# A change to a kernel

A Trainium2 kernel in raw Bass. Each change is traced through the code before it is run; then its result is given, and at the end why.

## The inputs

From the reference program:

~~~python
D_MODEL = 1024
BATCH = 1
SEQ = 128
DEPTH = 2
DEC_BATCH = 1
DEC_SEQ = 128
PAST_LEN = 128
F32 = jnp.float32
GRID_W = 64
HEAD_DIM = 64
HEADS_PER_GROUP = D_MODEL // (4 * HEAD_DIM)
MIX_WIDTH = 4 * HEADS_PER_GROUP * HEAD_DIM
WIN_HEADS = HEADS_PER_GROUP
WIN_KV_HEADS = WIN_HEADS // 2
WINDOW = 128
BLOCK = 128
DIFF_HEADS = HEADS_PER_GROUP
DIFF_HALF = HEAD_DIM // 2
MLA_HEADS = HEADS_PER_GROUP
MLA_Q_RANK = 3 * D_MODEL // 16
MLA_KV_RANK = D_MODEL // 8
MLA_NOPE = HEAD_DIM
MLA_ROPE = HEAD_DIM // 2
MLA_VDIM = HEAD_DIM
NA_HEADS = HEADS_PER_GROUP
NA_ROWS = 8
NA_COLS = 16
D_FF = ((8 * D_MODEL // 3 + 127) // 128) * 128
N_EXPERTS = 8
TOP_K = 2
D_FF_EXPERT = 7 * D_MODEL // 2
ROPE_THETA = 10000.0
EPS = 1e-6
NEG_INF = -1e30
DENSE_KEY_LIMIT = 2048
Q_BLOCK = 128
IN_WIDTH = sum(IN_SIZES)
kernel_name = 'hybrid_diffusion_parallel_heads_step'
~~~

The reference program's inputs, by name, type and shape:

~~~text
x_prompt: float32 [1, 128, 1024]
x_sample: float32 [1, 128, 1024]
cache_win_k: float32 [1, 2, 2, 128, 64]
cache_win_v: float32 [1, 2, 2, 128, 64]
cache_diff_k: float32 [1, 2, 4, 128, 64]
cache_diff_v: float32 [1, 2, 4, 128, 64]
cache_mla_ckv: float32 [1, 2, 128, 128]
cache_mla_kpe: float32 [1, 2, 128, 32]
cache_na_k: float32 [1, 2, 4, 128, 64]
cache_na_v: float32 [1, 2, 4, 128, 64]
c: float32 [1, 1024]
c_ctx: float32 [1024]
w_ada: float32 [2, 1024, 6144]
b_ada: float32 [2, 6144]
norm_mix_pre: float32 [2, 1024]
norm_mix_post: float32 [2, 1024]
norm_ffn_pre: float32 [2, 1024]
norm_ffn_post: float32 [2, 1024]
w_in: float32 [2, 1024, 2400]
w_o: float32 [2, 1024, 1024]
win_sink: float32 [2, 4]
diff_lq1: float32 [2, 32]
diff_lk1: float32 [2, 32]
diff_lq2: float32 [2, 32]
diff_lk2: float32 [2, 32]
diff_subln: float32 [2, 64]
mla_q_norm: float32 [2, 192]
mla_kv_norm: float32 [2, 128]
mla_wuq: float32 [2, 192, 384]
mla_wukv: float32 [2, 128, 512]
na_rpb: float32 [2, 4, 15, 31]
ffn_w_gate: float32 [1, 1024, 2816]
ffn_w_up: float32 [1, 1024, 2816]
ffn_w_down: float32 [1, 2816, 1024]
moe_router: float32 [1, 1024, 8]
moe_w_gate: float32 [1, 8, 1024, 3584]
moe_w_up: float32 [1, 8, 1024, 3584]
moe_w_down: float32 [1, 8, 3584, 1024]
~~~

## The kernel

This version passes the check below. Parts that the changes do not touch are left out, as marked.

~~~python
import math
from contextlib import ExitStack
import numpy as np
import concourse.bass as bass
from concourse import mybir
F32 = mybir.dt.float32
F32R = mybir.dt.float32r
I32 = mybir.dt.int32
ALU = mybir.AluOpType
ACT = mybir.ActivationFunctionType
AX = mybir.AxisListType.X
P = 128
D = 1024
# ... lines 14 to 22 left out
NE = 8
# ... lines 24 to 32 left out
CAP = P
QA, KA, VA, QB, KB, VB, CQ, CKV, KPE, QD, KD, VD = 0, 256, 384, 512, 768, 1024, 1280, 1472, 1600, 1632, 1888, 2144
C_ID, C_UP, C_ONE, C_IOTA, C_ANTI, C_MASK = 0, 128, 256, 384, 512, 640
# ... lines 36 to 67 left out
        for half, pos in ((0, i // GRID_W), (1, i % GRID_W)):
# ... lines 69 to 78 left out
def stream():
    units = []
    ffn = [("ffn", 0, n) for n in range(3 * NFF)]
    def ada(l, *ns):
        return [("ada", l, n) for n in ns]
    for l in range(DEPTH):
        win = [("win", l, n) for n in range(2 * NWIN)]
        wo = [("wo", l, n) for n in range(4)]
        if l == 0:
# ... lines 88 to 99 stand in the diff
SPLIT = [u for u in STREAM if u[0] != "ada"]
AT = {u: r for r, u in enumerate(STREAM)}
FFN_U = SPLIT.index(("ffn", 0, 0))
# ... lines 103 to 109 stand in the diff
    if c < 9:
# ... lines 111 to 129 left out
def wo_u(l, j):
    return SPLIT.index(("wo", l, 0)) + 2 * j
# ... lines 132 to 139 left out
def program(nc, ins, outs):
# ... lines 141 to 144 left out
    with ExitStack() as ctx:
# ... lines 146 to 164 left out
        x_hi = sb("x_hi", [P, 2, D], F32R)
        probs_all = nc.alloc_sbuf_tensor_at("probs", [P, 2, 2, 4, 256], F32, offset=x_hi_at)
        x_lo = sb("x_lo", [P, 2, D], F32R)
# ... lines 168 to 185 left out
        pos = sb("pos", [P, 2, 2, NE + 1])
        comb = sb("comb", [P, 2, NE + 1])
        flag = sb("flag", [P, 1], I32)
# ... lines 189 to 209 left out
        acc = [region[:, 6144 + D * s:6144 + D * (s + 1)] for s in range(2)]
# ... lines 211 to 226 left out
        ps = ctx.enter_context(nc.psum_tensor("ps", [P, 8, 512], F32))
# ... lines 228 to 240 left out
        ada_used, row_evac, mod_ready = sem("ada_unit_used"), sem("row_evac"), sem("mod_ready")
        win_mm0, y_mm0 = sem("win_s0_done"), sem("y_s0_done")
        nsq, nrs, nxn, nT, nhi, nlo = (sem(n) for n in ("norm_sq", "norm_rstd", "norm_rows", "norm_T", "norm_hi", "norm_lo"))
# ... lines 244 to 256 left out
        psq, prs, gb, gbs, x_upd = (sem(n) for n in ("post_sq", "post_rstd", "gate_bcast", "gate_bcast_sbuf", "x_updated"))
        f_sil, f_h, f_T, f_hi, f_lo = (sem(n) for n in ("ffn_silu", "ffn_h", "ffn_hT", "ffn_h_hi", "ffn_h_lo"))
        r_mm, r_rowT, r_row, r_diff, r_exp, r_pos, r_ready = (sem(n) for n in ("rt_logits", "rt_rows", "rt_rows_evac", "rt_diff", "rt_exp", "rt_pos", "rt_ready"))
        m_pick, m_gath, m_xhi, m_xlo, m_pw, m_bT, m_back = (sem(n) for n in ("moe_pick", "moe_gather", "moe_x_hi", "moe_x_lo", "moe_pick_w", "moe_back_T", "moe_back"))
        m_sil, m_h, m_T, m_hi, m_lo = (sem(n) for n in ("moe_silu", "moe_h", "moe_hT", "moe_h_hi", "moe_h_lo"))
# ... lines 262 to 343 left out
        def _(sp):
            def slot_free(r):
# ... lines 346 to 348 left out
                if before is None:
                    sp.wait_ge(lo_done, r - NRAW - MOE_R + MOE_U + 1)
                elif before[0] == "ada":
                    sp.wait_ge(ada_used, ada_end(*before[1:]))
                else:
                    sp.wait_ge(lo_done, SPLIT.index(before) + 1)
# ... lines 355 to 434 left out
            sp.wait_ge(r_ready, 1)
# ... lines 436 to 445 left out
        def _(pool):
            steps = [0]
            def link(i):
                steps[0] += 1
                i.then_inc(pool_step, 1)
                pool.wait_ge(pool_step, steps[0])
# ... lines 452 to 467 left out
            def post_half(l, s):
                o = 24 + 3 * (4 * l + s)
                pool.wait_ge(psq, sq_count(l, 0, s, 0))
                link(pool.tensor_scalar(stat[:, 120 + o // 3:121 + o // 3], stat[:, o:o + 1], D * EPS, None, ALU.add))
# ... lines 472 to 517 left out
            for l in range(DEPTH):
# ... lines 519 to 525 left out
                for s in range(2):
# ... lines 527 to 530 left out
                    link(pool.tensor_scalar(stat[:, o + 3:o + 4], stat[:, o + 1:o + 2], 1.0 / P, EPS, ALU.mult, ALU.add))
# ... lines 532 to 538 left out
                    rstd(stat[:, o + 8:o + 12], stat[:, o:o + 4], HD * EPS, drs)
# ... lines 540 to 545 stand in the diff
                    post_rstd(l, 0, s)
# ... lines 547 to 553 left out
            def rows_of_experts():
                pool.wait_ge(m_h, 1)
                for i in range(3):
                    pool.dma_start(y_dram[P * i:P * i + P, :], acc[i % 2]).then_inc(m_rows, 16)
                for s in range(2):
                    pool.wait_ge(r_row, s + 1)
                    pool.dma_start(h_dram[P * s:P * s + P, :], hrow[s]).then_inc(m_hrow, 16)
                pool.wait_ge(m_idx, 1)
                pool.wait_ge(m_hrow, 32)
# ... lines 563 to 569 stand in the diff
                            pool.wait_ge(m_rows, 48 + 16 * (e - 2))
                        pool.wait_ge(m_y0, e - 1)
                        pool.indirect_dma_start(y_dram, bass.IndirectOffsetOnAxis(ap=to_row[:, e - 2:e - 1], axis=0), y_row, None,
                                                compute_op=ALU.add).then_inc(m_rows, 16)
                pool.wait_ge(m_rows, 48 + 16 * (NE - 2))
                pool.wait_ge(m_y0, NE - 1)
                pool.indirect_dma_start(y_dram, bass.IndirectOffsetOnAxis(ap=to_row[:, NE - 2:NE - 1], axis=0), y_row, None,
                                        compute_op=ALU.add).then_inc(m_rows, 16)
                pool.wait_ge(m_rows, 48 + 16 * (NE - 1))
                for s in range(2):
                    pool.dma_start(acc[s], y_dram[P * s:P * s + P, :]).then_inc(m_sum, 16)
# ... lines 581 to 584 left out
        def _(act):
            split = [0]
            def hi(t, c):
# ... lines 588 to 592 left out
                act.activation(split_hi(c, slice(0, width(c))), raw[:, r % NRAW, 0:width(c)], ACT.Copy).then_inc(hi_done, 1)
            def split_to(end):
                for u in range(split[0], end):
                    hi(0, u)
                split[0] = max(split[0], end)
            steps = [0]
            def link(i):
                steps[0] += 1
                i.then_inc(act_step, 1)
                act.wait_ge(act_step, steps[0])
            act.wait_ge(in_c, 32)
            act.activation(rows_s, rows_c, ACT.Silu).then_inc(cond_silu, 1)
            def rows(l, k):
                m = SECTIONS.index((l, k))
                if m >= 2:
                    act.wait_ge(col_T, m - 1)
                act.wait_ge(ada_used, ada_end(l, 4 * k + 3))
                act.activation(mrow[:, m % 2, :], row_ps(m), ACT.Copy).then_inc(row_evac, 1)
# ... lines 611 to 623 left out
            def norm_h(l, which, s):
# ... lines 625 to 627 left out
                act.wait_ge(mod_ready, SECTIONS.index((l, 3 * which + (0 if which == 0 else 1))) + 1)
# ... lines 629 to 634 left out
            def norm_hi(l, which, s):
                q = 4 * l + 2 * which + s
                for h in range(2):
                    act.wait_ge(nh[h], q + 1)
                    act.activation(x_hi[:, s, 512 * h:512 * h + 512], h_of(l, which)[s][:, 512 * h:512 * h + 512],
                                   ACT.Copy).then_inc(nhi, 1)
# ... lines 641 to 665 left out
            def post_half(l, s, j):
                q = 4 * l + s
                n = sq_count(l, 0, s, j)
                y_done(l, 0, s, j)
                if n > 1:
                    act.wait_ge(psq, n - 1)
                act.activation(junk[:, 0:512], ps[:, 2 + 2 * s + j, :], ACT.Square,
                               accum_out=stat[:, 24 + 3 * q + j:25 + 3 * q + j]).then_inc(psq, 1)
# ... lines 674 to 682 left out
            def gate_rows(l, which, s, n, b):
                act.wait_ge(gb, 2 * (4 * l + 2 * which + s) + n + 1)
                act.activation(xn[:, s, 512 * n:512 * n + 512], ps[:, b, :], ACT.Copy).then_inc(gbs, 1)
            def ffn():
# ... lines 687 to 689 left out
                def h_round(f):
                    act.wait_ge(f_T, f + 1)
                    act.activation(h_hi[:, :], ps[:, 0, :], ACT.Copy).then_inc(f_hi, 1)
# ... lines 693 to 702 left out
                for f in range(NFF - 1):
                    block(0, FFN_U + 2 + 3 * f, f, begun=f == 0)
                    if f == 7:
                        rows(1, 1)
                split[0] = FFN_U + 2 + 3 * (NFF - 1)
                split_to(FFN_U + 3 * NFF)
                split_to(win_u(1, 0) + 1)
                rows(1, 0)
                h_round(NFF - 1)
                split_to(win_u(1, 0) + 2)
            def route():
                for s in range(2):
# ... lines 715 to 729 stand in the diff
                    act.wait_ge(used, gu_end)
                    act.activation(sil, ps[:, 6, :], ACT.Silu).then_inc(m_sil, 1)
                def h_round(n):
                    act.wait_ge(m_T, n + 1)
                    act.activation(h_hi[:, :], ps[:, 0, :], ACT.Copy).then_inc(m_hi, 1)
# ... lines 735 to 747 left out
                def back_copy(e):
# ... lines 749 to 752 left out
                    act.activation(back[:, :, :], ps[:, 1, 0:256].rearrange("p (s c) -> p s c", s=2), ACT.Copy).then_inc(m_back, 1)
                def expert(e, first, last=False):
# ... lines 755 to 782 left out
                    h_round(n0 + (NJ - 1))
# ... lines 784 to 789 stand in the diff
                if not p:
                    expert(NE - 1, False, last=True)
                y_round(NE - 1, last=True)
            for l in range(DEPTH):
# ... lines 794 to 823 left out
                for j in range(NWIN):
# ... lines 825 to 828 left out
                    for dst, src in proj_copies(0, j):
                        last = act.activation(dst, src, ACT.Copy)
                    last.then_inc(win_evac[0], 1)
                    if j == NWIN - 2:
                        c_sq(0)
                        act.activation(kp4[0].rearrange("p (h d) -> p h d", h=4),
                                       proj[0][:, KPE:KPE + 32].unsqueeze(1).to_broadcast([P, 4, 32]), ACT.Copy).then_inc(kp4_ready[0], 1)
                    split_to(min(win_u(l, j) + 4, win_u(l, NWIN)))
                for k in range(len(FIRST[0])):
# ... lines 838 to 845 stand in the diff
                    if i in (0, 2, 4, 6):
# ... lines 847 to 859 stand in the diff
                split_to(wo_u(l, 0) + 4)
                for n in range(2):
                    gate_rows(l, 0, 1, n, n)
                post_half(l, 1, 0)
                act.wait_ge(out_ctx[l], NOUT)
# ... lines 865 to 888 stand in the diff
            n = act.value_load(flag[0:1, 0:1], min_val=0, max_val=2 * P)
            with act.If(n > CAP):
# ... lines 891 to 895 left out
        def _(dve):
            steps, split = [0], [0]
            def link(i):
                steps[0] += 1
                i.then_inc(dve_step, 1)
                dve.wait_ge(dve_step, steps[0])
# ... lines 902 to 907 left out
            def split_to(end):
                for u in range(split[0], end):
                    lo(0, u)
                split[0] = max(split[0], end)
# ... lines 912 to 924 left out
            def section(l, k):
                sections[0] += 1
                assert SECTIONS[sections[0] - 1] == (l, k)
                dve.wait_ge(col_T, sections[0])
                src = col_ps(l, k).rearrange("p (t i s) -> p i t s", i=2, s=2)
                def col(v):
                    return v.rearrange("p (i t) -> p i t", i=2).unsqueeze(3).to_broadcast([P, 2, 4, 2])
                def two(v):
                    return v.rearrange("p (i t) s -> p i t s", i=2)
                if k % 3 == 0:
                    dve.tensor_tensor(two(mod[:, l, k, :, :]), src, col(bcol[:, l, k, :]), ALU.add).then_inc(mod_ready, 1)
                else:
                    link(dve.tensor_tensor(two(mtmp[:, :, :]), src, col(bcol[:, l, k, :]), ALU.add))
                    g = gcol[:, {1: 0, 2: 1, 4: 2, 5: 3}[k], l, :]
                    dve.scalar_tensor_tensor(out=mod[:, l, k, :, :], in0=mtmp[:, :, :], scalar=1.0 if k % 3 == 1 else 0.0,
                                             in1=b2(g, 2), op0=ALU.add, op1=ALU.mult).then_inc(mod_ready, 1)
                dve.wait_ge(mod_ready, sections[0])
# ... lines 942 to 950 left out
            def norm_lo(l, which, s):
                q = 4 * l + 2 * which + s
                for h in range(2):
                    n = slice(512 * h, 512 * h + 512)
                    dve.wait_ge(nhi, 2 * q + h + 1)
                    dve.tensor_sub(x_lo[:, s, n], h_of(l, which)[s][:, n], x_hi[:, s, n]).then_inc(nlo, 1)
# ... lines 957 to 970 left out
            def prep(l, k):
# ... lines 972 to 975 left out
                if step == "BM":
                    mask = cst[:, C_MASK:C_MASK + P].unsqueeze(1).to_broadcast([P, 4, P])
                    dve.tensor_tensor(bm.rearrange("p (h k) -> p h k", h=4), ps[:, b, :].rearrange("p (h k) -> p h k", h=4),
                                      mask, ALU.add).then_inc(prep_evac[1], 1)
# ... lines 980 to 998 left out
            def soft_pre(l, i):
# ... lines 1000 to 1003 left out
                mx, nb = sm[:, s, 0:4], sm[:, s, 4:8]
                if it == "D" and s == 1:
# ... lines 1006 to 1011 left out
                    dve.tensor_scalar(nb, mx, -1.0, None, ALU.mult).then_inc(sm_bias, 1)
                    return
                link(dve.tensor_reduce(mx, v, AX, ALU.max))
                if it != "A":
                    dve.tensor_scalar(nb, mx, -sc, None, ALU.mult).then_inc(sm_bias, 1)
# ... lines 1017 to 1019 left out
                dve.tensor_scalar(nb, sm[:, s, 24:28], -1.0, None, ALU.mult).then_inc(sm_bias, 1)
# ... lines 1021 to 1047 left out
            def soft_out(l, i):
# ... lines 1049 to 1051 left out
                if it not in ("B0", "B1"):
                    xo = xn[:, s, O_COL[it]:O_COL[it] + 256]
                    if it == "A":
                        dve.tensor_tensor(xo.rearrange("p (h d) -> p h d", h=4), out_view(s).rearrange("p (h d) -> p h d", h=4),
                                          b2(sm[:, s, 20:24], HD), ALU.mult).then_inc(o_evac, 1)
                    else:
                        dve.tensor_tensor(xo.rearrange("p (b a d) -> p a b d", b=2, a=2), out_view(s).rearrange("p (a b d) -> p a b d", a=2, b=2),
                                          sm[:, s, 20:24].rearrange("p (a b) -> p a b", a=2).unsqueeze(3).to_broadcast([P, 2, 2, HD]),
                                          ALU.mult).then_inc(o_evac, 1)
# ... lines 1061 to 1063 left out
                dve.tensor_tensor(ob, o, b2(sm[:, s, 20:24:2], HD), ALU.mult).then_inc(o_evac, 1)
                dve.wait_ge(o_evac, n)
                if it == "B1":
# ... lines 1067 to 1069 left out
                    dve.tensor_reduce(stat[:, st:st + 4], otmp[:, :].rearrange("p (h d) -> p h d", h=4), AX,
                                      ALU.add).then_inc(dsq, 1)
            def gated(l, which, s, j=None):
                q = 4 * l + 2 * which + s
                dve.wait_ge(psq, sq_count(l, which, s, j))
                dve.wait_ge(gbs, 2 * q + 2)
# ... lines 1076 to 1081 left out
            def residual(l, which, s):
                q = 4 * l + 2 * which + s
                dve.wait_ge(prs, q + 1)
                dve.scalar_tensor_tensor(out=x[:, s, :], in0=xn[:, s, :], scalar=stat[:, 26 + 3 * q:27 + 3 * q], in1=x[:, s, :],
                                         op0=ALU.mult, op1=ALU.add).then_inc(x_upd, 1)
# ... lines 1087 to 1112 left out
            def route():
                R = [rt[:, i, :].rearrange("p (s e) -> p s e", s=2) for i in range(8)]
                col = [rt[:, 11, 2 * i:2 * i + 2] for i in range(8)]
                logit, eq, sel1, sel2, rest, mask, wt, tmp = R
                m1, t, m2, dm, ex, g1, g2, mx = col
                rev = cst[:, C_REV8:C_REV8 + 8].unsqueeze(1).to_broadcast([P, 2, NE])
                def first_max(sel, v, m):
                    link(dve.tensor_reduce(m, v, AX, ALU.max))
                    link(dve.tensor_tensor(eq, v, b2(m, NE), ALU.is_equal))
                    link(dve.tensor_tensor(eq, eq, rev, ALU.mult))
                    link(dve.tensor_reduce(t, eq, AX, ALU.max))
                    link(dve.tensor_tensor(sel, eq, b2(t, NE), ALU.is_equal))
                dve.wait_ge(r_mm, 1)
                link(dve.tensor_copy(logit, ps[:, 2, 0:16].rearrange("p (s e) -> p s e", s=2)))
# ... lines 1127 to 1154 stand in the diff
                    dve.tensor_scalar(pick[:, s, :], iota, pos[:, 1, s, bass.ds(e, 1)], None, ALU.is_equal)
                    last = dve.tensor_scalar(pickw[:, s, :], iota, pos[:, 1, s, bass.ds(e, 1)], comb[:, s, bass.ds(e, 1)],
                                             ALU.is_equal, ALU.mult)
                last.then_inc(m_pick, 1)
            def picks_of(first, end):
                for e in range(first, end):
                    for s in range(2):
                        last = dve.tensor_scalar(pick_all[:, e, s, :], cst[:, C_IOTA:C_IOTA + P], pos[:, 0, s, e:e + 1], None, ALU.is_equal)
                return last
            def slot_tables():
# ... lines 1165 to 1168 left out
                dve.tensor_scalar(from_row[:, :], val[:, :, 1], 1.0, 0.0, ALU.subtract, ALU.max)
# ... lines 1170 to 1178 stand in the diff
                    dve.wait_ge(m_sil, n + 2)
                    dve.wait_ge(used, up_end)
                    dve.tensor_mul(hid, ps[:, 7, :], sil).then_inc(m_h, 1)
# ... lines 1182 to 1184 left out
                def y_rest(e):
                    dve.wait_ge(m_y0, e + (8 * p + 1))
                    dve.scalar_tensor_tensor(out=y_lo[:, :].rearrange("p (a b) -> p a b", a=2), in0=ps[:, 2:4, :],
                                             scalar=gate if p else gates_e[:, e:e + 1],
                                             in1=y_hi[:, :].rearrange("p (a b) -> p a b", a=2), op0=ALU.mult,
                                             op1=ALU.subtract).then_inc(m_y1, 1)
# ... lines 1191 to 1197 left out
                def expert(e, first, last=False):
# ... lines 1199 to 1207 left out
                    if first and not p:
                        dve.tensor_copy(slot_in[:, :, :, 0], comb[:, :, 0:NE])
                        dve.tensor_copy(slot_in[:, :, :, 1], cst[:, C_TOK:C_TOK + 2].unsqueeze(2).to_broadcast([P, 2, NE]))
                        picks_of(1, NE).then_inc(m_pick, 1)
                    lo(7 * e, b + 6)
                    if p:
# ... lines 1214 to 1220 stand in the diff
                    h_rest(n0)
# ... lines 1222 to 1234 left out
                    if not last:
# ... lines 1236 to 1244 stand in the diff
                if not p:
# ... lines 1246 to 1248 left out
            for l in range(DEPTH):
                lam_init = 0.8 - 0.6 * math.exp(-0.3 * l)
                if l == 0:
# ... lines 1252 to 1260 left out
                    for s in range(2):
                        dve.tensor_tensor(h[s][:, 0:4, :], h[s][:, 0:4, :], b2(mod[:, 0, 0, 0:4, s], P), ALU.add).then_inc(nh[0], 1)
# ... lines 1263 to 1314 left out
                link(dve.tensor_scalar(par[:, R_SUB:R_SUB + 64], par[:, R_SUB:R_SUB + 64], (1.0 - lam_init) * math.sqrt(HD), None, ALU.mult))
                soft_pre(l, 0)
                soft_pre(l, 1)
                for i in range(10):
# ... lines 1319 to 1321 left out
                    if i + 2 < 10:
# ... lines 1323 to 1330 stand in the diff
                        n = 2 * l + s
# ... lines 1332 to 1334 left out
                        link(dve.tensor_tensor(o4, o4, b2(stat[:, st:st + 4], HD), ALU.mult))
                        dve.tensor_tensor(o4, o4, par[:, R_SUB:R_SUB + 64].unsqueeze(1).to_broadcast([P, 4, HD]),
                                          ALU.mult).then_inc(o_ready, 1)
                    if i >= 6:
                        split_to(wo_u(l, 0) + {6: 1, 7: 1, 8: 2, 9: 3}[i])
                for s in range(2):
# ... lines 1341 to 1346 stand in the diff
                split_to(wo_u(l, 2) + 2 - l)
# ... lines 1348 to 1366 stand in the diff
            n = dve.value_load(flag[0:1, 0:1], min_val=0, max_val=2 * P)
            with dve.If(n > CAP):
# ... lines 1369 to 1372 left out
            for s in range(2):
                residual(1, 1, s)
        @block.tensor
        def _(pe):
# ... lines 1377 to 1408 left out
            def ada(l, n):
                r, h, m = AT["ada", l, n], n % 2, SECTIONS.index((l, n // 4))
                if n % 4 == 0:
                    same = [i for i in range(m) if row_bank(i) == row_bank(m)]
                    if same:
                        pe.wait_ge(row_evac, same[-1] + 1)
                        if row_bank(m) == 1:
                            pe.wait_ge(mod_ready, same[-1] + 1)
                pe.wait_ge(raw_in[r % NRAW], 16 * (r // NRAW + 1))
                for kt in range(4):
                    last = pe.matmul(row_ps(m)[CG * kt:CG * kt + CG, :], cond[:, 4 * h + kt, n // 2 % 2, :],
                                     raw[:, r % NRAW, 512 * kt:512 * kt + 512], start=n % 4 == 0, stop=n % 4 == 3)
                last.then_inc(ada_used, 1)
            def columns(l, k):
                m = SECTIONS.index((l, k))
                pe.wait_ge(row_evac, m + 1)
                if m:
                    pe.wait_ge(mod_ready, m)
                for kt in range(4):
                    last = pe.matmul(col_ps(l, k)[:, 4 * kt:4 * kt + 4], mrow[:, m % 2, P * kt:P * kt + P],
                                     cst[:, C_SEL:C_SEL + 4], start=True, stop=True)
                last.then_inc(col_T, 1)
            def cols(k, n):
                return slice(n * k, n * k + n)
            def norm_T(l, which, s):
                q = 4 * l + 2 * which + s
                if q >= 2:
                    pe.wait_ge(gbs, 2 * (q - q % 2))
                for k in range(KT):
                    if k % 4 == 0:
                        pe.wait_ge(nxn, 2 * q + k // 4 + 1)
                    last = pe.transpose(ps[:, T_bank(l, which, s) + k // 4, cols(k % 4, P)], xn[:, s, cols(k, P)], ident())
                    if k % 4 == 3:
                        last.then_inc(nT, 1)
# ... lines 1443 to 1446 left out
            def gates(l, which, s, n, b):
                k = 3 * which + 2
                pe.wait_ge(mod_ready, SECTIONS.index((l, k)) + 1)
                for i in range(4):
                    last = pe.matmul(ps[:, b, cols(i, P)], mod[:, l, k, 4 * n + i, s:s + 1].to_broadcast([P, P]), ident(),
                                     start=True, stop=True)
                last.then_inc(gb, 1)
# ... lines 1454 to 1524 left out
            def item_scores(l, i):
# ... lines 1526 to 1532 left out
                def rows(n):
                    return slice(64 * (n // 2), 64 * (n // 2) + 64) if s else slice(0, P)
                for group in ((0, 2), (1, 3)) if s else ((0,), (1,), (2,), (3,)):
# ... lines 1536 to 1540 left out
                    if it == "C":
                        k = nk * KEYS["rope"]
                        for n in group:
                            last = pe.matmul(v[:, n, :], qz[rows(n), QZ["rope"], s, n, :], keys[s][rows(n), k:k + nk], start=False, stop=True)
                last.then_inc(scores, 1)
            def item_T(l, i):
# ... lines 1547 to 1550 left out
                else:
# ... lines 1552 to 1559 stand in the diff
                last.then_inc(pT, 1)
            def item_out(l, i):
# ... lines 1562 to 1581 left out
                                         start=kb == 0, stop=kb == s)
# ... lines 1583 to 1590 stand in the diff
                some(9)
# ... lines 1592 to 1603 left out
                for i in range(10):
                    item_T(l, i)
                    if i + 2 < 10:
# ... lines 1607 to 1615 stand in the diff
                pe.wait_ge(o_evac, 10 * l + 9 + s)
                for k in range(KT):
                    last = pe.transpose(o_T(s)[:, k // 4, cols(k % 4, P)], xn[:, s, cols(k, P)], ident())
# ... lines 1619 to 1624 stand in the diff
                            pe.wait_ge(o_hi, 2 * l + s + 1)
                            pe.wait_ge(o_lo, 2 * l + s + 1)
                        for h in range(2):
                            last = products_of(s, wo_u(l, j) + h, [(ps[:, 2 + 2 * s + j, :], *xcols(s, 4 * h + k), cols(k, 512),
                                                                    h == 0 and k == 0, h == 1 and k == 3) for k in range(4)])
                            if j == s == h == 0:
# ... lines 1631 to 1644 stand in the diff
                                    for s in range(2) for k in range(KT)])
# ... lines 1646 to 1658 left out
                def block(c, f):
# ... lines 1660 to 1664 left out
                    if 1 <= f <= 4:
                        pe.wait_ge(gbs, f + 3)
# ... lines 1667 to 1676 left out
                for s in range(2):
                    if s:
                        pe.wait_ge(row_evac, SECTIONS.index((0, 5)) + 1)
# ... lines 1680 to 1699 left out
            def route():
# ... lines 1701 to 1710 stand in the diff
                        last = pe.matmul(ps[:, 2, cols(s, NE)], hT[s][:, cols(k, P)], rtr[:, k, :], start=k == 0, stop=k == KT - 1)
                    if s:
                        last.then_inc(r_mm, 1)
# ... lines 1714 to 1722 stand in the diff
                for n, pair in enumerate(((up, None), (one, up), (one, one))):
                    for s, m in enumerate(pair):
# ... lines 1725 to 1730 stand in the diff
                    pe.wait_ge(m_pick, n + 3 if p else 1)
                    for k in range(KT):
# ... lines 1733 to 1744 stand in the diff
                        pe.transpose(ps[:, 1, cols(t, P)], pick_all[:, NE - 1, t, :], ident())
# ... lines 1746 to 1749 left out
                def slot_T():
                    for t in range(2):
                        pe.transpose(ps[:, 1, cols(t, P)], pick[:, t, :], ident())
# ... lines 1753 to 1760 stand in the diff
                    pe.wait_ge(m_h, n + 2)
# ... lines 1762 to 1772 left out
                def combine(e):
# ... lines 1774 to 1776 left out
                    for s in range(2):
                        for h in range(2):
                            pe.matmul(ps[:, 4 - 2 * s + h, :], back[:, s, :], y_hi[:, cols(h, 512)], start=True, stop=False)
                            last = pe.matmul(ps[:, 4 - 2 * s + h, :], back[:, s, :], y_lo[:, cols(h, 512)], start=False, stop=True)
# ... lines 1781 to 1790 stand in the diff
                        if not first:
# ... lines 1792 to 1794 left out
                    gate_up(7 * e, b + 4, 0)
                    hidden_T(n0)
                    gate_up(7 * e + 1, b, 1)
# ... lines 1798 to 1804 left out
                    with pe.Fori(2, NJ) as j:
# ... lines 1806 to 1808 left out
                        gate_up(7 * e + j, b, 1)
# ... lines 1810 to 1814 left out
                        gathered_T(e + 1)
# ... lines 1816 to 1825 stand in the diff
                if not p:
                    expert(NE - 1, False, last=True)
                combine(NE - 1)
            for l in range(DEPTH):
                if l == 0:
                    pe.wait_ge(cond_ready, 1)
                    for n in (4, 5, 6, 7):
                        ada(0, n)
# ... lines 1834 to 1869 left out
            pe.wait_ge(r_ready, 1)
# ... lines 1871 to 1894 left out
~~~

## The check

Each version is built for the chip and then run in the instruction-level simulator with its race detector on. The run must end, and the outputs must be finite and agree with the reference within bounds. A version can fail by a data race, a semaphore race, a deadlock, NaN or inf, wrong values, a read of memory that it has not written, or a refusal by the build. The simulator fills memory that was never written with NaN and refuses most reads of bytes that still belong to an earlier tile. The race detector takes semaphore waits and drains, with what follows from them, as order. Queue order serves between TensorE's matmuls and transposes, except in the row-tile case below; on another engine it does not order a compute instruction's write after an earlier compute instruction's read, whatever the distance. It also counts as data races, when nothing orders them, two engines on one PSUM bank and 32-partition quadrant, reads included; two matmuls from different row tiles of one tiling mode into one bank and quadrant; and two Pool instructions in which different Q7 cores both read or both write the same 16 partitions, the cores being counted from each operand's start partition. A wait on an engine's compute instruction covers its earlier compute instructions. Most reads of SBUF or PSUM bytes last written under another tensor's name are refused, padding included.

## Change 1, to the kernel above

~~~diff
--- before.py
+++ after.py
@@ -88,12 +88,12 @@
             units += ada(0, 4, 5, 6, 7, 0, 1, 2, 3) + win + ada(0, 8, 9, 10, 11)
         else:
             units += win[:2] + ada(1, 8, 9, 10, 11) + win[2:]
-        units += ada(l, 12, 13, 14, 15, 16, 17) + wo[:1] + ada(l, 18) + wo[1:2] + ada(l, 19, 20, 21) + wo[2:]
-        if l == 0:
+        if l:
+            units += ada(1, 12, 13, 14, 15) + wo[:2] + ada(1, 16) + wo[2:3] + ada(1, 17) + wo[3:] + ada(1, 18, 19, 20, 21, 22, 23)
+        else:
+            units += ada(0, 12, 13, 14, 15, 16, 17) + wo[:1] + ada(0, 18) + wo[1:2] + ada(0, 19, 20, 21) + wo[2:]
             units += ffn[:2] + ada(0, 22, 23) + ffn[2:23] + ada(1, 4, 5) + ffn[23:26] + ada(1, 6, 7) + ffn[26:29]
             units += ada(1, 0, 1) + ffn[29:31] + ada(1, 2, 3) + ffn[31:]
-        else:
-            units += ada(1, 22, 23)
     return units
 STREAM = stream()
 ADA = [u for u in STREAM if u[0] == "ada"]
@@ -103,7 +103,10 @@
 MOE_R, MOE_U = len(STREAM), len(SPLIT)
 SECTIONS = [(l, k) for l in range(DEPTH) for k in (1, 0, 2, 3, 4, 5)]
 ROW_BANK = {(0, 1): 7, (0, 0): 6, (1, 1): 1, (1, 0): 1}
-COL_BANK = {(0, 1): 7, (0, 0): 6, (1, 5): 3}
+COL_BANK = {(0, 1): 7, (0, 0): 6, (0, 4): 6, (1, 4): 6, (1, 5): 7}
+ITEM_ADA = [{0: 12, 1: 13, 2: 14, 3: 15, 4: 16, 5: 17, 8: 18, 9: 19}, {8: 16, 9: 17}]
+OUT_ADA = [(20, 21), (18, 19)]
+ITEM_COLS = [{2: (0, 2), 6: (0, 3)}, {0: (1, 2), 2: (1, 3)}]
 def row_bank(m):
     return ROW_BANK.get(SECTIONS[m], 7)
 def slot(c):
@@ -540,6 +543,10 @@
                 if l:
                     pool.wait_ge(o_evac, 20)
                     pool.dma_start(rtr, router[0].rearrange("(k p) e -> p k e", p=P)).then_inc(in_rtr, 16)
+                    for s in range(2):
+                        pool.memset(acc[s], 0.0)
+                    pool.memset(comb[:, :, :], 0.0)
+                    pool.memset(pos[:, :, :, :], -1.0 - 2 * P).then_inc(m_h, 1)
                 for s in range(2):
                     post_half(l, s)
                 for s in range(2):
@@ -563,7 +570,7 @@
                 pool.wait_ge(m_rows, 48)
                 for e in range(NE):
                     if e:
-                        pool.wait_ge(m_gath, e)
+                        pool.wait_ge(m_gath, 2 * e)
                         pool.indirect_dma_start(g_row, None, h_dram, bass.IndirectOffsetOnAxis(ap=from_row[:, e:e + 1], axis=0)).then_inc(m_grow, 16)
                     if e > 1:
                         if e > 2:
@@ -715,15 +722,17 @@
                     act.wait_ge(r_rowT, s + 1)
                     act.activation(hrow[s].rearrange("p (a b) -> p a b", a=2), ps[:, 4 * s:4 * s + 2, :], ACT.Copy).then_inc(r_row, 1)
                     if s == 0:
-                        split_to(MOE_U + 3)
-                    for n in range(2):
-                        gate_rows(1, 1, s, n, 6 + n)
+                        split_to(MOE_U + 2)
                 act.wait_ge(r_diff, 1)
                 act.activation(rt[:, 11, 8:10], rt[:, 11, 6:8], ACT.Exp).then_inc(r_exp, 1)
                 act.activation(rt[:, 9, 0:1], rt[:, 11, 6:7], ACT.Copy).then_inc(m_sil, 1)
+                for s in range(2):
+                    for n in range(2):
+                        gate_rows(1, 1, s, n, 6 - 6 * s + n)
             def gathered_hi(n):
-                act.wait_ge(m_gath, n + 1)
-                act.activation(x_hi[:, 0, :].rearrange("p (a b) -> p a b", a=2), ps[:, 4:6, :], ACT.Copy).then_inc(m_xhi, 1)
+                for h in range(2):
+                    act.wait_ge(m_gath, 2 * n + (h + 1))
+                    act.activation(x_hi[:, 0, 512 * h:512 * h + 512], ps[:, 4 + h, :], ACT.Copy).then_inc(m_xhi, 1)
             def moe(p):
                 b = MOE_U + 42 * NE * p
                 def silu(gu_end):
@@ -784,6 +793,8 @@
                     if not last:
                         gathered_hi(e + (8 * p + 1))
                 gathered_hi(8 * p)
+                if p == 0:
+                    split_to(MOE_U + 3)
                 expert(0, True)
                 with act.Fori(1, NE if p else NE - 1) as e:
                     expert(e, False)
@@ -838,8 +849,7 @@
                     prep(l, k)
                 act.wait_ge(lam_s, l + 1)
                 act.activation(lam[:, 2:4], lam[:, 0:2], ACT.Exp).then_inc(lam_e, 1)
-                if l == 0:
-                    rows(0, 2)
+                rows(l, 2 + l)
                 for i in range(2):
                     exps(l, i)
                 for i in range(10):
@@ -847,13 +857,17 @@
                         prep(l, len(FIRST[0]) + i // 2)
                     if i + 2 < 10:
                         exps(l, i + 2)
-                    if i in (3, 7):
-                        rows(l, 3 + i // 4)
+                    if l == 0 and i == 3:
+                        rows(0, 3)
                     if i >= 6:
                         split_to(wo_u(l, 0) + {6: 1, 7: 1, 8: 2, 9: 3}[i])
+                if l == 0:
+                    rows(0, 4)
                 for s in range(2):
                     act.wait_ge(oT, 2 * l + s + 1)
                     act.activation(x_hi[:, s, :].rearrange("p (a b) -> p a b", a=2), o_T(s), ACT.Copy).then_inc(o_hi, 1)
+                    if l and s == 0:
+                        rows(1, 4)
                 for n in range(2):
                     gate_rows(l, 0, 0, n, n)
                 post_half(l, 0, 0)
@@ -865,24 +879,22 @@
                 split_to(wo_u(l, 2) + 2 - l)
                 post_half(l, 0, 1)
                 norm_sq(l, 1, 0)
+                if l:
+                    post_half(l, 1, 1)
                 norm_scale(l, 1, 0)
-                post_half(l, 1, 1)
+                if l == 0:
+                    post_half(l, 1, 1)
                 norm_h(l, 1, 0)
                 if l == 0:
                     norm_hi(l, 1, 0)
-                else:
-                    rows(l, 5)
-                    split_to(wo_u(l, 2) + 2)
                 norm_sq(l, 1, 1)
                 norm_scale(l, 1, 1)
-                if l == 0:
-                    rows(l, 5)
+                rows(l, 5)
                 norm_h(l, 1, 1)
                 if l == 0:
                     norm_hi(l, 1, 1)
                     split_to(FFN_U + 3)
                     ffn()
-            split_to(MOE_U + 2)
             route()
             moe(0)
             act.wait_ge(r_ready, 1)
@@ -1127,28 +1139,29 @@
                 first_max(sel1, logit, m1)
                 link(dve.scalar_tensor_tensor(out=rest, in0=sel1, scalar=-3.0e38, in1=logit, op0=ALU.mult, op1=ALU.add))
                 first_max(sel2, rest, m2)
-                link(dve.tensor_add(mask, sel1, sel2))
-                dve.tensor_sub(dm, m2, m1).then_inc(r_diff, 1)
+                dve.tensor_sub(dm, m2, m1)
+                dve.tensor_add(mask, sel1, sel2).then_inc(r_diff, 1)
+                dve.wait_ge(m_h, 1)
+                dve.wait_ge(r_pos, 1)
                 for s in range(2):
-                    last = dve.memset(acc[s], 0.0)
-                last.then_inc(m_h, 1)
+                    last = dve.scalar_tensor_tensor(out=tmp[:, s, :], in0=ps[:, 3, 8 * s:8 * s + 8], scalar=1.0,
+                                                    in1=mask[:, s, :], op0=ALU.add, op1=ALU.mult)
+                link(last)
+                link(dve.tensor_scalar(pos[:, 0, :, 0:NE], tmp, 1.0, None, ALU.subtract))
+                picks_of(0, 1).then_inc(m_pick, 1)
+                dve.tensor_scalar(pos[:, 1, :, 0:NE], tmp, 1.0 + CAP, None, ALU.subtract)
+                link(dve.tensor_reduce(mx[:, 0:1], ps[:, 3, 16:24], AX, ALU.max))
+                dve.tensor_copy(flag[:, :], mx[:, 0:1]).then_inc(r_ready, 1)
+                split_to(MOE_U + 2)
+                gathered_lo(0)
                 dve.wait_ge(r_exp, 1)
                 link(dve.tensor_scalar(tmp[:, 0, 0:2], ex, 1.0, None, ALU.add))
                 link(dve.reciprocal(g1, tmp[:, 0, 0:2]))
                 link(dve.tensor_mul(g2, ex, g1))
                 link(dve.tensor_tensor(wt, sel1, b2(g1, NE), ALU.mult))
                 link(dve.tensor_tensor(tmp, sel2, b2(g2, NE), ALU.mult))
-                link(dve.memset(comb[:, :, :], 0.0))
-                link(dve.memset(pos[:, :, :, :], -1.0 - 2 * P))
                 link(dve.tensor_add(comb[:, :, 0:NE], wt, tmp))
-                dve.wait_ge(r_pos, 1)
-                for s in range(2):
-                    link(dve.scalar_tensor_tensor(out=tmp[:, s, :], in0=ps[:, 3, 8 * s:8 * s + 8], scalar=1.0,
-                                                  in1=mask[:, s, :], op0=ALU.add, op1=ALU.mult))
-                for p in range(2):
-                    link(dve.tensor_scalar(pos[:, p, :, 0:NE], tmp, 1.0 + CAP * p, None, ALU.subtract))
-                link(dve.tensor_reduce(mx[:, 0:1], ps[:, 3, 16:24], AX, ALU.max))
-                dve.tensor_copy(flag[:, :], mx[:, 0:1]).then_inc(r_ready, 1)
+                split_to(MOE_U + 3)
             def picks(e):
                 iota = cst[:, C_IOTA:C_IOTA + P]
                 for s in range(2):
@@ -1170,9 +1183,10 @@
                 link(dve.tensor_scalar(t, val[:, :, 1], 0.0, cst[:, C_DUM:C_DUM + 1], ALU.is_equal, ALU.mult))
                 dve.scalar_tensor_tensor(out=to_row[:, :], in0=val[:, :, 1], scalar=-1.0, in1=t, op0=ALU.add, op1=ALU.add).then_inc(m_idx, 1)
             def gathered_lo(n):
-                dve.wait_ge(m_xhi, n + 1)
-                dve.tensor_sub(x_lo[:, 0, :].rearrange("p (a b) -> p a b", a=2), ps[:, 4:6, :],
-                               x_hi[:, 0, :].rearrange("p (a b) -> p a b", a=2)).then_inc(m_xlo, 1)
+                for h in range(2):
+                    dve.wait_ge(m_xhi, 2 * n + (h + 1))
+                    dve.tensor_sub(x_lo[:, 0, 512 * h:512 * h + 512], ps[:, 4 + h, :],
+                                   x_hi[:, 0, 512 * h:512 * h + 512]).then_inc(m_xlo, 1)
             def moe(p):
                 b = MOE_U + 42 * NE * p
                 def hidden(n, up_end):
@@ -1214,7 +1228,7 @@
                         if not first:
                             accumulate(e - 1)
                         dve.wait_ge(m_bT, e + 2)
-                        dve.wait_ge(m_gath, e + 9)
+                        dve.wait_ge(m_gath, 2 * e + 18)
                         picks(e + 1)
                     lo(7 * e, b + 7)
                     lo(7 * e, b + 8)
@@ -1236,9 +1250,7 @@
                         gathered_lo(e + (8 * p + 1))
                 if p:
                     picks(0)
-                else:
-                    picks_of(0, 1).then_inc(m_pick, 1)
-                gathered_lo(8 * p)
+                    gathered_lo(8)
                 expert(0, True)
                 with dve.Fori(1, NE if p else NE - 1) as e:
                     expert(e, False)
@@ -1323,8 +1335,8 @@
                         soft_pre(l, i + 2)
                     if i in (1, 3, 5, 7):
                         prep(l, len(FIRST[1]) + i // 2)
-                    if i in (2, 4, 8):
-                        section(l, {2: 2, 4: 3, 8: 4}[i])
+                    if i in ITEM_COLS[l]:
+                        section(*ITEM_COLS[l][i])
                     soft_out(l, i)
                     if i in (6, 7):
                         s = i - 6
@@ -1341,6 +1353,7 @@
                     dve.wait_ge(o_hi, 2 * l + s + 1)
                     dve.tensor_sub(x_lo[:, s, :].rearrange("p (a b) -> p a b", a=2), o_T(s),
                                    x_hi[:, s, :].rearrange("p (a b) -> p a b", a=2)).then_inc(o_lo, 1)
+                section(l, 4)
                 gated(l, 0, 0, 0)
                 split_to(wo_u(l, 0) + 4)
                 gated(l, 0, 1, 0)
@@ -1348,19 +1361,20 @@
                 gated(l, 0, 0, 1)
                 residual(l, 0, 0)
                 gated(l, 0, 1, 1)
+                if l:
+                    residual(l, 0, 1)
                 dve.wait_ge(out_ctx[l], NOUT)
                 norm_h(l, 1, 0)
-                residual(l, 0, 1)
                 if l == 0:
+                    residual(l, 0, 1)
                     norm_lo(l, 1, 0)
-                split_to(wo_u(l, 2) + 2)
+                    split_to(wo_u(l, 2) + 2)
                 norm_h(l, 1, 1)
                 if l == 0:
                     norm_lo(l, 1, 1)
                     split_to(FFN_U + 3)
                     ffn()
             section(1, 5)
-            split_to(MOE_U + 3)
             route()
             moe(0)
             dve.wait_ge(r_ready, 1)
@@ -1552,8 +1566,8 @@
                     pe.wait_ge(probs_ready, n + 1)
                 if n:
                     pe.wait_ge(pt_evac, n)
-                if i in (3, 5, 9):
-                    pe.wait_ge(mod_ready, SECTIONS.index((l, {3: 2, 5: 3, 9: 4}[i])) + 1)
+                if i - 1 in ITEM_COLS[l]:
+                    pe.wait_ge(mod_ready, SECTIONS.index(ITEM_COLS[l][i - 1]) + 1)
                 for kb in range(1 + i % 2):
                     for h in range(2 if pairs else 4):
                         last = pe.transpose(ps[:, kb, cols(h, P)], probs(i)[:, 2 * h if pairs else h, cols(kb, P)], ident())
@@ -1583,8 +1597,7 @@
                 last.then_inc(o_mm, 1)
             def attention(l):
                 def some(n):
-                    if l == 0:
-                        ada(0, n)
+                    ada(l, n + 4 * l)
                 some(8)
                 for k in range(3):
                     prep(l, 0, k)
@@ -1607,9 +1620,10 @@
                         item_scores(l, i + 2)
                     if i < 8:
                         prep(l, i % 2, len(FIRST[i % 2]) + i // 2)
-                    ada(l, 12 + i)
-                    if i in (2, 4, 8):
-                        columns(l, {2: 2, 4: 3, 8: 4}[i])
+                    if i in ITEM_ADA[l]:
+                        ada(l, ITEM_ADA[l][i])
+                    if i in ITEM_COLS[l]:
+                        columns(*ITEM_COLS[l][i])
                     item_out(l, i)
             def out_T(l, s):
                 pe.wait_ge(o_ready, 2 * l + s + 1)
@@ -1619,6 +1633,8 @@
                 last.then_inc(oT, 1)
             def out_projection(l):
                 out_T(l, 0)
+                for n in OUT_ADA[l]:
+                    ada(l, n)
                 for j in range(2):
                     for s in range(2):
                         if j == 0:
@@ -1631,14 +1647,18 @@
                                 out_T(l, 1)
                         if s == 0:
                             last.then_inc(y_mm0, 1)
+                        if j == s == 0:
+                            columns(l, 4)
                         if j == 0:
                             if s:
                                 pe.wait_ge(gbs, 2 * (4 * l + 1))
                             for n in range(2):
                                 gates(l, 0, s, n, n)
-                ada(l, 22)
+                ada(l, 22 - 2 * l)
                 norm_T(l, 1, 0)
-                ada(l, 23)
+                ada(l, 23 - 2 * l)
+                if l:
+                    ada(1, 22)
             def dense():
                 def gate_up(t, c, up):
                     products(t, c, [(ps[:, 6 + s, 256 * up:256 * up + 256], *xcols(s, k), cols(k, 256), k == 0, k == KT - 1)
@@ -1701,10 +1721,9 @@
                 pe.wait_ge(in_rtr, 16)
                 for s in range(2):
                     if s:
+                        ada(1, 23)
+                        norm_T(1, 1, 1)
                         columns(1, 5)
-                        norm_T(1, 1, 1)
-                        for n in range(2):
-                            gates(1, 1, 0, n, 6 + n)
                     for h in range(2):
                         pe.wait_ge(nh[h], 6 + s + 1)
                     for k in range(KT):
@@ -1714,9 +1733,8 @@
                     for k in range(KT):
                         last = pe.transpose(ps[:, 4 * s + k // 4, cols(k % 4, P)], hT[s][:, cols(k, P)], ident())
                     last.then_inc(r_rowT, 1)
-                pe.wait_ge(gbs, 14)
                 for n in range(2):
-                    gates(1, 1, 1, n, 6 + n)
+                    gates(1, 1, 0, n, 6 + n)
                 pe.wait_ge(r_diff, 1)
                 up, one = cst[:, C_UP:C_UP + P], cst[:, C_ONE:C_ONE + P]
                 mask = [rt[:, 5, cols(s, NE)] for s in range(2)]
@@ -1725,6 +1743,9 @@
                         if m is not None:
                             last = pe.matmul(ps[:, 3, cols(n, NE)], m, mask[s], start=s == 0, stop=s == 1 or pair[1] is None)
                 last.then_inc(r_pos, 1)
+                pe.wait_ge(r_row, 1)
+                for n in range(2):
+                    gates(1, 1, 1, n, n)
             def moe(p):
                 b = MOE_U + 42 * NE * p
                 def gather(n):
@@ -1733,12 +1754,14 @@
                         for s in range(2):
                             last = pe.matmul(ps[:, 4 + k // 4, cols(k % 4, P)], hrow[s][:, cols(k, P)], pick[:, s, :] if p else pick_all[:, 0, s, :],
                                              start=s == 0, stop=s == 1)
-                    last.then_inc(m_gath, 1)
+                        if k % 4 == 3:
+                            last.then_inc(m_gath, 1)
                 def gathered_T(n):
                     pe.wait_ge(m_grow, 16 * n)
                     for k in range(KT):
                         last = pe.transpose(ps[:, 4 + k // 4, cols(k % 4, P)], g_row[:, cols(k, P)], ident())
-                    last.then_inc(m_gath, 1)
+                        if k % 4 == 3:
+                            last.then_inc(m_gath, 1)
                 def slots():
                     pe.wait_ge(m_pick, 2)
                     for t in range(2):
@@ -1753,8 +1776,11 @@
                     for t in range(2):
                         last = pe.matmul(ps[:, 1, 256:257], pickw[:, t, :], cst[:, C_ONE:C_ONE + 1], start=t == 0, stop=t == 1)
                     last.then_inc(m_bT, 1)
-                def gate_up(t, c, up):
+                def gate_up(t, c, up, x=None):
                     for h in range(2):
+                        if x is not None:
+                            pe.wait_ge(m_xhi, 2 * x + (h + 1))
+                            pe.wait_ge(m_xlo, 2 * x + (h + 1))
                         products(t, c + h, [(ps[:, 6 + up, :], *xcols(0, 4 * h + k), cols(k, 512), h == 0 and k == 0, h == 1 and k == 3)
                                             for k in range(4)])
                 def hidden_T(n):
@@ -1781,10 +1807,8 @@
                         last.then_inc(m_c, 1)
                 def expert(e, first, last=False):
                     n0 = 7 * e + 56 * p
-                    pe.wait_ge(m_xhi, e + (8 * p + 1))
-                    pe.wait_ge(m_xlo, e + (8 * p + 1))
                     pe.wait_ge(m_sil, n0 + 1)
-                    gate_up(7 * e, b, 0)
+                    gate_up(7 * e, b, 0, e + 8 * p)
                     pe.wait_ge(m_h, n0 + 1)
                     gate_up(7 * e, b + 2, 1)
                     if p:
@@ -1816,10 +1840,11 @@
                     down(7 * e, b + 40, n0 + (NJ - 1), final=True)
                 if p == 0:
                     pe.wait_ge(r_row, 2)
-                    pe.wait_ge(gbs, 16)
                 else:
                     pe.wait_ge(m_acc, 2)
                 gather(0)
+                if p == 0:
+                    pe.wait_ge(gbs, 16)
                 expert(0, True)
                 with pe.Fori(1, NE if p else NE - 1) as e:
                     expert(e, False)
~~~

### Trace

1. The hunks in order:
- Stream: the layer 1 order becomes ada 12-15, wo0, wo1, ada16, wo2, ada17, wo3, ada 18-23.
- Tables: column banks (0,4) and (1,4) in 6, (1,5) in 7; new `ITEM_ADA`, `OUT_ADA`, `ITEM_COLS`.
- Pool: memsets of `acc`, `comb`, `pos` with `m_h`; `m_gath` wait 2e.
- ACT: gate rows of route later, in banks 6,7 and 0,1; gathered halves; rows, `post_half` and splits moved.
- DVE: route reordered, memsets removed; `gathered_lo` in halves; picks wait 2e+18; sections and residual moved.
- PE: ada, columns and gates moved; `m_gath` per half; `x` waits in `gate_up`.

2. Ada coverage. Layer 0 `some` gives 8-11, items give 12-17, then 18 and 19, `OUT_ADA` 20,21, then 22,23. Layer 1 `ada(l, n + 4 * l)` gives 12-15, items 16,17, out 18,19, then 20, 21, 22, and 23 in route. Every unit is used once, in stream order.

3. Sections. DVE layer 0: (0,2) at item 2, (0,3) at item 6, then `section(l, 4)`. Layer 1: (1,2) at 0, (1,3) at 2, (1,4), (1,5). PE `columns` use the same tables. The item_T wait uses item i-1. ACT `rows(l, 2 + l)` gives (0,2) and (1,3), then (0,3), (0,4), (1,4), (1,5). rows(1,5) has m=11 and waits `col_T` 10, met by columns(1,3). Both `mrow` parities are safe.

4. Can (1,5) hang? PE needs `nh` 7 for the s=0 logits, then runs ada23, norm_T(1,1,1), columns(1,5). ACT has done norm_h(1,1,0) and norm_scale(1,1,1) before `rows(l, 5)`, which needs only ada23. Then norm_h follows. No cycle there.

5. Bank 7 holds row (1,5), then column (1,5). `columns` waits `row_evac` 12, then writes. norm_T(1,1,1) now precedes that wait; does it touch bank 7? The earlier order wrote gates into 6 and 7 right after norm_T with no `nh` wait, so a transposed result there would have been destroyed. Its bank is elsewhere. The gates into 7 wait `mod_ready` 12, after DVE has read the column.

6. Gates(1,1,1) go to banks 0,1, read by the first hrow copy; `pe.wait_ge(r_row, 1)` orders that. ACT's `gate_rows(1, 1, s, n, 6 - 6 * s + n)` gives 6,7 then 0,1, matching. `gbs` 16 after gather(0) protects banks 6, 7, 0 and 1 before the expert. gather(0) writes 4,5 after `r_row` 2.

7. Memsets. Pool writes `acc`, `comb`, `pos` after `o_evac` 20. Column NE of `comb` and of `pos` is written there before any read. The last memset increments `m_h`; a wait covers Pool's earlier ones. DVE waits `m_h` 1 before touching `pos` or `comb`, and only later increments it, so the increments have one order. What else occupies `acc`'s part of `region` after attention is in left-out lines.

8. DVE route. `dm` is followed by `mask` with `r_diff`, whose completion covers both. `r_pos` precedes the read of bank 3. Both `tmp` writes are linked before `pos`. `pos[:, 0]` is linked before `picks_of(0, 1)`. `m_pick` 1 lets PE gather. The `pos[:, 1]` write and the reduce are covered by the link. The later `tmp` writes follow that link, so the earlier reads are finished. `flag` reads `mx` after its link.

9. Could `gathered_lo(0)` inside route hang? It waits `m_xhi` 1: ACT does gathered_hi(0) after the gate rows, which need PE gates and `r_row` 1; gather(0) needs `r_row` 2 and `m_pick` 1, both already given. DVE's `r_exp` wait comes later and ACT gave it earlier. No cycle.

10. Halves. Gather 0 gives `m_gath` 1,2. Pool at e=1 waits 2, the matmuls of gather(0), and at e=7 waits 14: from e=2 on, transposes of e-1 are done, so `g_row` is free. Second pass: 16 from pass 0, gather e+1 ends at 16+2(e+2)=2e+20, and gathering n=e+8 ends at 2e+18, the wait in picks. `gathered_hi(n)` waits 2n+1, 2n+2; `gate_up` with x waits the same on `m_xhi` and `m_xlo`. Both halves are awaited before anything later reuses banks 4,5.

11. The raw ring. ACT and DVE run `split_to(wo_u(l, 2) + 2 - l)`, which in layer 1 is MOE_U+1, before `post_half(l, 0, 1)`. The unit's load waits for STREAM[MOE_R - NRAW]. The preceding entries are 23, 22, 21, 20, 19, 18. PE uses ada20 before norm_T(1,1,0) but 21 after it, and that transpose needs ACT's `norm_scale`, after the split. So NRAW of 3 or less would close a cycle: load waits 21, PE waits nxn, ACT waits the load. NRAW of 4 or more leaves 20 or an older unit. ada20 itself waits `row_evac` 11 from rows(1,4), already run. The earlier order needed only an older wo3 at depth 3. NRAW stands in a left-out line; the inner expert loop advances six units with fixed slots, so it divides 6, giving 3 or 6 as the plausible values. The printed lines do not decide it.

12. Moved `post_half(l, 1, 1)` before `norm_scale`: its y is already complete or needs only splits made before, and `psq` order is unchanged. `residual(l, 0, 1)` before `norm_h(l, 1, 0)` on DVE needs `prs` from Pool, which needs that square sum, issued by ACT ahead of norm_scale. Closed.

13. Weighing: waits, banks and counts agree in all printed places. The riskiest new access is norm_T(1,1,1) beside the bank 7 row, closed by the bank argument of step 5. One open danger is the load of the first expert unit behind ada21, a hang only for a ring of three or less. With no printed line establishing that depth, the forecast is a pass, with deadlock as the main alternative.

Verdict before the run: it passes the check (chance of passing: 56 in 100).

### Result

The version passed the check. It also gave the right result on a Trainium2 chip.

## Why change 1 passed

A near version failed with a data race:

~~~text
PsumBankConflict: PSUM bank conflict (core 0): PE WRITE(ps) and the earlier Activation READ(ps) both use PSUM bank 0, partitions 0-31, and nothing orders them: the earlier instruction is Activation instruction #356 and engine PE is only synchronized with Activation instructions through #355.
Prior Instruction I-1693 : ACT Activation wait:S[rt_rows]>=1 out=[dt.float32@region_set+2048:[[11904, 128], [1, 1024]]] in=[dt.float32@ps_set:[[4096, 128], [1, 1024]], 0, 1, 0] func=ActivationFunctionType.Copy  update:S[rt_rows_evac]++1
[cut]
~~~

From that version to this one:

~~~diff
--- before.py
+++ after.py
@@ -1744,4 +1744,5 @@
                             last = pe.matmul(ps[:, 3, cols(n, NE)], m, mask[s], start=s == 0, stop=s == 1 or pair[1] is None)
                 last.then_inc(r_pos, 1)
+                pe.wait_ge(r_row, 1)
                 for n in range(2):
                     gates(1, 1, 1, n, n)
~~~

The riskiest edit is the new home of the second gate rows. The old `gates(1, 1, 1, n, 6 + n)` reused banks 6 and 7 behind `pe.wait_ge(gbs, 14)`. The new `gates(1, 1, 1, n, n)` writes banks 0 and 1, which still hold the transposes that ACT copies into `hrow[0]` through `ps[:, 4 * s:4 * s + 2, :]` with s = 0.

PE's other nearby wait, `pe.wait_ge(r_diff, 1)`, is met by DVE from the logits and says nothing of that copy. The added `pe.wait_ge(r_row, 1)` does, because the copy itself carries `.then_inc(r_row, 1)`.

The near version lacks only this wait. Its message shows an ACT Copy that waits `rt_rows`>=1, reads 1024 columns from the start of `ps` (banks 0 and 1) and updates `rt_rows_evac`. It is ACT #356, while PE is synchronized only through #355. The PE write is not printed by name; likely it is the first of these gate matmuls.

The deciding rule is the checker's bank rule, which the message states. The PSUM page gives the same hazard for a TensorE write against a ScalarE read.

The second copy, from banks 4 and 5, is guarded by `pe.wait_ge(r_row, 2)` before `gather(0)`, and `pe.wait_ge(gbs, 16)` precedes the first expert.

The trace in hindsight. The forecast was right. Step 6 decided it: it names banks 0 and 1, the first hrow copy and `pe.wait_ge(r_row, 1)`. 

Step 13 ranks norm_T(1,1,1) as riskiest, while the near run points to step 6.

Step 5 infers the transpose bank, since `T_bank` is left out. Step 7 leaves open what else uses `region`, and step 11 guesses a ring of 3 or 6. Step 2's "Every unit is used once" rests on left-out lines for ada(1, 8) to ada(1, 11).

The pass settles the doubts of steps 7 and 11 for the check: by step 11's own count a depth of 3 makes the load of MOE_U wait for ada21, so the ring must be deeper.

To carry over. When a PE write is moved to a PSUM bank that another engine drains, check that PE's waits cover that very drain, by its own increment, by that of a later compute instruction of the same engine, or through another engine that waited for it, since a wait on a third engine's result computed from other data need not cover it.
